# A change to a kernel

A Trainium2 kernel in raw Bass. Each change is traced through the code before it is run; then its result is given, and at the end why.

## The inputs

From the reference program:

~~~python
D_MODEL = 1024
BATCH = 1
SEQ = 512
DEPTH = 2
HEAD_DIM = 64
ATTN_HEADS = 8
ATTN_KV_HEADS = 2
ATTN_GROUP = ATTN_HEADS // ATTN_KV_HEADS
WINDOW = 128
ATTN_BLOCK = 128
ROPE_THETA = 10000.0
RET_HEADS = 4
RET_DK = 64
RET_DV = 64
RET_CHUNK = 128
GLA_HEADS = 4
GLA_DK = 32
GLA_DV = 64
GLA_CHUNK = 64
GLA_GATE_RANK = 16
GLA_GATE_NORMALIZER = 16.0
EPS = 1e-6
ATTN_W = ATTN_HEADS * HEAD_DIM
RET_W = RET_HEADS * RET_DV
GLA_W = GLA_HEADS * GLA_DV
D_MIX = ATTN_W + RET_W + GLA_W
IN_SIZES = (
    ATTN_HEADS * HEAD_DIM, ATTN_KV_HEADS * HEAD_DIM, ATTN_KV_HEADS * HEAD_DIM, ATTN_W,
    RET_HEADS * RET_DK, RET_HEADS * RET_DK, RET_HEADS * RET_DV, RET_W,
    GLA_HEADS * GLA_DK, GLA_HEADS * GLA_DK, GLA_HEADS * GLA_DV, GLA_W,
    GLA_GATE_RANK,
)
D_IN = sum(IN_SIZES)
IN_SPLITS = [int(s) for s in np.cumsum(IN_SIZES)[:-1]]
Q_BLOCK = 128
LN_EPS = 1e-5
RMS_EPS = 1e-5
N_BUCKETS = 32
MAX_DISTANCE = 2048
N_BIAS_COLS = 16
A_HEADS = 4
A_QK = 64
A_V = 128
D_V = 64
def setup_inputs(seed=0):
    out = dict(first_inputs(seed))
    for name, value in second_inputs(seed + 1).items():
        if name != "x":
            out[name + "_2"] = value
    return out
def setup_inputs(seed=0):
    import zlib
    import numpy as np
    out = dict(_drawn_inputs(seed))
    spreads = {}
    factors = {'pre_norm_gain': 3.238,
     'post_norm_gain': 5.763,
     'attn_sinks': 8.0,
     'gla_gate_b': 8.0,
     'gla_norm_gain': 7.901,
     'ev_lambda_2': 3.077,
     'ev_subln_2': 8.0,
     'od_cmp_pe_2': 7.821,
     'od_q_norm_2': 8.0,
     'od_kv_norm_2': 8.0,
     'ffn_conv_b_2': 8.0}
    for name, (base, spread) in spreads.items():
        noise = np.random.default_rng([zlib.crc32(name.encode()), seed]).standard_normal(out[name].shape)
        drawn = base * np.exp(spread * noise) if base else spread * noise
        out[name] = jnp.asarray(drawn.astype(out[name].dtype))
    for name, factor in factors.items():
        out[name] = (out[name] * factor).astype(out[name].dtype)
    return out
~~~

## The kernel

This version passes the check below. Parts that the changes do not touch are left out, as marked.

~~~python
from contextlib import ExitStack
import numpy as np
import concourse.bass as bass
from concourse import mybir
F32 = mybir.dt.float32
F32R = mybir.dt.float32r
I32 = mybir.dt.int32
ACT = mybir.ActivationFunctionType
ALU = mybir.AluOpType
AX = mybir.AxisListType
P = 128
T = 512
B = 128
NB = T // B
D = 1024
KD = D // P
NEG = -1e30
LAYERS = 2
# ... lines 19 to 23 left out
SLOTS = 4
TILE = T * 4
HSPAN = 896
BUCKETS = 32
WIDEST = 1280
NTILES = 34
# ... lines 30 to 38 left out
def constants():
# ... lines 40 to 43 left out
    for n, half in enumerate((32, 16)):
        for m in range(P):
            if m % (2 * half) < half:
                rot[n, m + half, m] = -1
            else:
                rot[n, m - half, m] = 1
    ones = np.ones((P, P))
# ... lines 51 to 57 stand in the diff
    out["mla_rope"] = np.stack([np.cos(ang), np.sin(ang)], 1)
    j, i = np.arange(P)[:, None], np.arange(T)[None]
    gam = 1 - 2.0 ** (-5 - np.arange(4))
    out["decay"] = np.stack([np.where(i >= j, g ** np.maximum(i - j, 0), 0) / 8 for g in gam], 1)
# ... lines 62 to 79 left out
        self.given, self.taken, self.last = {}, {}, None
        self.job = self.seg = self.turn = self.group = self.sq = self.step = 0
        self.emptied = {"act": 0, "dve": 0}
        self.first = self.depth = self.base = 0
    def signals(self, sem):
        self.given[id(sem)] = self.given.get(id(sem), 0) + 1
        self.last = (sem, self.given[id(sem)])
        return sem
    def after(self, sem, n=1):
        self.taken[id(sem)] = self.taken.get(id(sem), 0) + n
        return self.taken[id(sem)]
# ... lines 91 to 97 left out
def build(nc, io, cst, out, stop=None):
    ctx = ExitStack()
    with ctx:
        ends = {"end": -(-nc.sbuf_base // 32) * 32}
# ... lines 102 to 106 left out
        X = sb("X", [KD, T])
        H = sb("H", [KD, T])
        Z = sb("Z", [NTILES, T])
        BIAS = sb("BIAS", [8 * HSPAN])
        RING = sb("RING", [2 * SLOTS, 8, P])
        S = sb("S", [2, WIDEST])
        E = sb("E", [2, WIDEST])
        ends["end"] += 64
        ET = sb("ET", [2, WIDEST // B, B])
        HI = split("HI", 8, ends["E"] + 2 * TILE)
        LO = split("LO", 8, ends["H"])
# ... lines 118 to 123 left out
        MATS = sb("MATS", [8, P])
        SMALL = sb("SMALL", [1000])
# ... lines 126 to 138 left out
        VEC = sb("VEC", [366])
# ... lines 140 to 143 left out
        IDN, ROT64, ROT32, ONES_D, ONES_64, ONES_128, ONES_384, ONES_256 = (MATS[:, i, :] for i in range(8))
# ... lines 145 to 153 left out
        BMOD, LNG, LNB, CONVB = (VEC[:, c0:c0 + a * n].rearrange("p (a k) -> p a k", a=a)
# ... lines 155 to 165 left out
        WINDOW = BIAS[:, 2560:2816]
# ... lines 167 to 169 left out
        ROPE = BIAS[:, 3584:5632].rearrange("p (a t) -> p a t", a=4)
        GK1 = BIAS[:, 5632:6400]
        BFULL4 = BIAS[:, 0:2048].rearrange("p (h x) -> p h x", h=4)
        BD4 = BIAS[:, 3072:5120].rearrange("p (h x) -> p h x", h=4)
        BWIN = BIAS[:, 2048:3072].rearrange("p (h x) -> p h x", h=4)
# ... lines 175 to 181 stand in the diff
        VC = SMALL[0:31, 576:704].rearrange("p (g d) -> p g d", g=2)
        H1 = SMALL[:, 704:828].rearrange("p (h c) -> p h c", h=2)
        GATES = SMALL[:, 860:956]
        SQ4 = S.rearrange("p a t -> p (a t)")[:, 0:2048].rearrange("p (a t) -> p a t", a=4)
        RS4 = ET.rearrange("p a b q -> p (a b q)")[:, 0:2048].rearrange("p (a t) -> p a t", a=4)
        STAT = S.rearrange("p a t -> p (a t)").rearrange("p (a t) -> p a t", a=5)
        SQS, XSUM, SQSUM, MEAN2 = STAT[:, 0:2, :], STAT[:, 2, :], STAT[:, 3, :], STAT[:, 4, :]
        MEAN = STAT[:, 3, :]
# ... lines 190 to 195 stand in the diff
        PRODUCT = BIAS[:, 6144:6656]
        CMPIN = BIAS[:, 0:1984].rearrange("p (a l c) -> p a l c", a=2, l=16)
        def z(i, n=1):
            return Z[:, i, :] if n == 1 else Z[:, i:i + n, :].rearrange("p a t -> p (a t)")
        def ztok(i, tt, c0, n):
# ... lines 201 to 203 left out
        HOT_CUTS = [(c, min(T, VEC_LEN - c)) for c in range(0, VEC_LEN, T)]
        PAIR_S = S.rearrange("p a t -> p (a t)")[:, 0:1542].rearrange("p (r a t) -> p r a t", r=3, a=2)
        E_FLAT = E.rearrange("p a t -> p (a t)")
        PAIR_ET = ET.rearrange("p a b q -> p (a b q)")[:, 1024:2560].rearrange("p (r a b q) -> p r a b q", r=3, a=2, b=2)
        def pair_e(r, a, n):
# ... lines 209 to 214 stand in the diff
        RET_E = [spare("RETE0", WSPLIT + 4 * TILE, [2, T])[:, :, :], spare("RETE1", WSPLIT + 6 * TILE, [2, T])[:, :, :]]
        GQ_OWN = spare("GQ_OWN", WSPLIT + 6 * TILE, [2, T])
        GQ1, GQ2 = (z(29), GQ_OWN[:, 0, :]), (z(30), GQ_OWN[:, 1, :])
        UNIT_AT, UNIT_BLOCKS = (0, 2560, 3328, 5376, 6912), (3, 0, 2, 1)
        SE = [spare(f"SE{i}", ends["S"] + 4 * UNIT_AT[i], [UNIT_AT[i + 1] - UNIT_AT[i]]) for i in range(4)]
        ET_SLOTS = [spare(f"ETW{i}", WSPLIT + i * TILE, [4, P])[:, :, :] for i in range(8)] \
            + [MROPE[:, i, :].rearrange("p (a q) -> p a q", a=4) for i in range(2)]
        GS, GTMP = [z(31), z(32), z(25), BIAS[:, 6400:6912]], z(33)
        def sem(name):
            return ctx.enter_context(nc.semaphore(name))
        pe_step, act_step, dve_step = sem("pe_step"), sem("act_step"), sem("dve_step")
        pe_met, act_met, dve_met = sem("pe_met"), sem("act_met"), sem("dve_met")
        const_in, x_in, table_out, bias_in, stored = (sem(n) for n in ("const_in", "x_in", "table_out", "bias_in", "stored"))
        sum_ready, mean_ready, msq_ready, mean_sq, var_ready, row_ready, sq_taken, mean_kept = (
            sem(n) for n in ("sum_ready", "mean_ready", "msq_ready", "mean_sq", "var_ready", "row_ready", "sq_taken", "mean_kept"))
        mod_dve = sem("mod_dve")
        first_in, rows_in, c_ready = sem("first_in"), sem("rows_in"), sem("c_ready")
        loaded = [sem(f"loaded{i}") for i in range(SLOTS)]
        mod_loaded = [sem(f"mod_loaded{k}") for k in range(KD)]
        mod_used, mod_rows, mod_columns, hot_in, pos_in, mats_in, mod_rows_dve, mod_added = (
            sem(n) for n in ("mod_used", "mod_rows", "mod_columns", "hot_in", "pos_in", "mats_in", "mod_rows_dve", "mod_added"))
        w_hi, w_split, w_used, hi_ready, lo_ready = (sem(n) for n in ("w_hi", "w_split", "w_used", "hi_ready", "lo_ready"))
        acc_ready, acc_free_act, acc_free_dve = sem("acc_ready"), sem("acc_free_act"), sem("acc_free_dve")
# ... lines 238 to 243 stand in the diff
            sem(f"swa_{n}") for n in ("scores", "free", "max", "exp", "recip", "probs", "turned", "turn_free", "values", "mixed"))
        ret_scores, ret_masked, ret_values, ret_mixed = (sem(f"ret_{n}") for n in ("scores", "masked", "values", "mixed"))
        gla_far, gla_far_free, gla_own, gla_near, gla_weighed, gla_values, gla_mixed, gla_sums = (
            sem(f"gla_{n}") for n in ("far", "far_free", "own", "near", "weighed", "values", "mixed", "sums"))
        conv_ready, gelu_ready, cmp_ready = sem("conv_ready"), sem("gelu_ready"), sem("cmp_ready")
        side_dve, side_act = sem("side_dve"), sem("side_act")
        def cols(w, c0, n, k0=0, nk=KD):
            return (0, n, nk, w[k0 * P:(k0 + nk) * P, c0:c0 + n].rearrange("(k p) n -> p k n", p=P))
        def at(part, d0):
            return (d0,) + part[1:]
        def job(kind, chunks, src, dst, how="copy", by="act", m=P, **more):
            return dict(kind=kind, chunks=chunks, src=src, dst=dst, how=how, by=by, m=m, **more)
        def feat(w, c0, src, dst, m=P, nk=KD, **more):
            chunks = [[cols(w, c0, m, k0, min(8, nk - k0))] for k0 in range(0, nk, 8)]
            return job("F", chunks, src, dst, m=m, **more)
        def followed(jobs, follower):
            got = []
            for n, j in enumerate(jobs):
                got.append(j)
                if n:
                    got.append(follower(jobs[n - 1]))
            got.append(follower(jobs[-1]))
            for n, g in enumerate(got):
# ... lines 267 to 278 stand in the diff
            return HI[:, k, :], LO[:, k, :]
# ... lines 280 to 300 left out
        def between(jobs, others):
# ... lines 302 to 307 left out
            for n, g in enumerate(got):
                if g["kind"] == "C2":
                    g["back"] = n - max(k for k in range(n) if got[k]["kind"] == "C")
                if "of" in g:
                    g["back"] = n - max(k for k in range(n) if got[k] is g["of"])
            return got
        AQ, AK, RQ, RK, AG, RG, GG, GQ, GK, AV, RV, GV, GAT, BT, Q1, Q2, LA, TMP = (
            0, 4, 6, 8, 10, 14, 16, 18, 19, 20, 21, 23, 25, 26, 27, 28, 31, 32)
# ... lines 316 to 330 stand in the diff
            return jobs
        def out_jobs(w, nk, how):
            if how == "copy":
                return [feat(w, 128 * n, src, z(n), nk=nk, n=n) for n in range(KD)]
            return [feat(w, 128 * n, src, X[:, n, :], nk=nk, how="res", by="dve", n=n) for n in range(KD)]
# ... lines 336 to 363 left out
        def cmp_jobs():
            got = []
            for kv in range(2):
                w1 = io["od_cmp_w1_2"][0, kv]
                for h in range(2):
                    got.append(dict(kind="C", by="act", how="gelu", kv=kv, h=h,
                                    chunks=[[cols(w1, 128 * h, P, 0, 8)], [cols(w1, 128 * h, P, 8, 8)]]))
                part = cols(io["od_cmp_w2_2"][0, kv], 0, 64, 0, 2)
                got.append(dict(kind="C2", by="act", how="kct" if kv == 0 else "vc", kv=kv, back=1,
                                chunks=[[part, at(part, 64)] if kv == 0 else [part]]))
# ... lines 374 to 395 left out
        def half(tile, h, t0, n):
            return Z[64 * (h % 2):64 * (h % 2) + 64, tile, t0:t0 + n]
        def hout(tile, h, b):
            return H[64 * (h % 2):64 * (h % 2) + 64, tile, b * B:b * B + B]
        def unit(groups, turns, values, dst, scale, joint=False, diff=False, gates=None, late=False):
# ... lines 401 to 414 left out
        def group(q, k, n, bias, side=False):
# ... lines 416 to 422 left out
        def swa_pairs():
            got = []
            for t in range(4):
                for b in range(NB):
# ... lines 427 to 433 stand in the diff
        MIX_SLOTS = 18
        def block_range(n):
            return range(n // B)
        def even_units():
            got = []
            for h0 in (0, 2):
                for b in UNIT_BLOCKS:
                    n = (b + 1) * B
                    bias = back(BFULL4[:, h0:h0 + 2, :], b * B + 127, n)
# ... lines 443 to 447 left out
            for t in range(2):
                for b in UNIT_BLOCKS:
                    groups, turns, values, c = [], [], [], 0
                    for br, view in ((0, BWIN), (1, BD4), (2, BD16)):
                        k0 = max(0, b - 1) if br == 0 else 0
# ... lines 453 to 463 left out
        def odd_units():
            got = []
            for t in range(4):
                g = t // 2
                for b in UNIT_BLOCKS:
# ... lines 469 to 473 left out
                    bias = back(BFULL8[:, 2 * t:2 * t + 2, :], B * b + 511, n)
# ... lines 475 to 482 left out
                    gates = [GATES[:, b * 24 + br * 8 + 2 * t:b * 24 + br * 8 + 2 * t + 2] for br in range(3)]
                    got.append(unit(groups, [[(a, 0, 31) for a in range(2)]] + fours(turns), values,
                                    H[:, t, b * B:b * B + B], 64 ** -0.5, gates=gates, late=b == 0))
            for t in range(4):
                for b in UNIT_BLOCKS:
# ... lines 488 to 491 left out
                    bias = back(CAUSAL, b * B + 127, n).unsqueeze(1).broadcast_to([P, 2, n])
# ... lines 493 to 557 left out
        def split_chunks():
            c, landed, n_jobs, n_used, got = 0, [0] * SLOTS, 0, 0, []
            for s, l in stages:
                n_jobs += BANKS.get(s, 0)
                for j in jobs_of(s, l):
                    for i, parts in enumerate(j["chunks"]):
                        landed[c % SLOTS] += 16 * len(parts)
                        if j["kind"] == "F":
                            last = i == len(j["chunks"]) - 1
                            n_used += not last
# ... lines 568 to 574 stand in the diff
        C_IN = 16 * 3
        ROWS_IN = 16 * sum(len(g) for g in VECTORS[1:])
        block = ctx.enter_context(nc.Block())
        @block.gpsimd
        def _(pool):
            n_const = [0]
            def load(dst, src):
                n_const[0] += 1
                pool.dma_start(dst, src).then_inc(const_in, 16)
# ... lines 584 to 593 stand in the diff
                load(DECAY, cst["decay"])
                load(UPPER, cst["upper"])
                load(WINDOW, cst["window"])
                load(SUBM, cst["sub"])
                load(HEADS, cst["heads"])
# ... lines 599 to 601 left out
        def _(sp):
            freed = []
            n_jobs, n_split, n_mod = 0, 0, KD + 3
            w_mod = io["w_mod"][0]
            sp.dma_start(XIN[:, 0:2, :], io["x"][0, 0:2 * P, :].rearrange("(b p) n -> p b n", p=P)).then_inc(x_in, 16)
# ... lines 607 to 613 left out
            for s, l in stages:
                js = jobs_of(s, l)
                n_jobs += BANKS.get(s, 0)
                for n, j in enumerate(js):
                    for parts in j["chunks"]:
# ... lines 619 to 623 left out
                        if j["kind"] == "M":
# ... lines 625 to 627 left out
                            continue
                        for d0, m, nk, part in parts:
                            sp.dma_start(RING[:, c % SLOTS, 0:nk, d0:d0 + m], part).then_inc(loaded[c % SLOTS], 16)
                        if j["kind"] == "F":
                            n_split += 1
# ... lines 633 to 639 stand in the diff
                    sp.dma_start(out.rearrange("(b p) n -> p b n", p=P)[:, :, k * P:k * P + 2 * P],
                                 XIN[:, :, k * P:k * P + 2 * P]).then_inc(stored, 16)
                sp.wait_ge(stored, 16 * KD // 2)
        @block.tensor
        def _(pe):
            me = Side()
            mm = nc.tensor.matmul
# ... lines 647 to 650 left out
            def begin(by):
                if me.job >= me.depth:
                    pe.wait_ge(*freed[me.job - me.depth])
# ... lines 654 to 658 left out
            def slot(parts):
                c = at_chunk[0] % SLOTS
                landed[c] += 16 * len(parts)
                pe.wait_ge(loaded[c], landed[c])
                at_chunk[0] += 1
                return RING[:, c], parts[0][2]
# ... lines 665 to 694 left out
            def last_sums(mean, squares):
                if mean:
                    pe.wait_ge(*freed[-1])
                    mm(MEAN_PS, ONES_D, X[:, KD - 1, :], start=False, stop=True).then_inc(me.signals(mean_ready), 1)
                pe.wait_ge(sq_ready, squares + KD)
                mm(MSQ_PS, ONES_D, SQS[:, (KD - 1) % 2, :], start=False, stop=True).then_inc(me.signals(msq_ready), 1)
            def square_sum(k, ring, squares):
                pe.wait_ge(sq_ready, squares + k + 1)
                mm(MSQ_PS, ONES_D, ring[:, k % 2, :], start=(k == 0), stop=(k == KD - 1)) \
                    .then_inc(me.signals(sq_taken if k < KD - 1 else msq_ready), 1)
            def linear(jobs, n_inputs, tail=None, meet=None, lag=LAG, at_step=None, also=None):
                n_taken, jobs = 0, list(jobs)
                if n_inputs > 1 and all(j["kind"] == "F" and j["chunks"][0][0][2] == n_inputs for j in jobs[0:2]):
# ... lines 708 to 713 stand in the diff
                        pe.wait_ge(*freed[me.job - 1 - j["back"]])
                    if j["kind"] == "R":
                        ins = mm(bank, j["rot"], j["of"]["dst"], start=True, stop=True)
                    elif j["kind"] == "V":
                        tile, m = j["of"]["dst"], j["of"].get("m", P)
                        for b in range(NB):
                            ins = nc.tensor.transpose(bank[:, b * m:b * m + m], tile[:, b * B:b * B + B], IDN[0:m, 0:m])
                    elif j["kind"] == "F":
                        k, total = 0, sum(parts[0][2] for parts in j["chunks"])
                        for parts in j["chunks"]:
                            nk, i2 = parts[0][2], at_split[0] % 2
# ... lines 725 to 728 left out
                            for i in range(nk):
                                if meet and j is jobs[0] and k == NF - 4:
                                    pe.wait_ge(act_met, meet)
                                    pe.wait_ge(dve_met, meet)
# ... lines 733 to 738 left out
                                ins = products(bank, i2, i, k, k == total - 1, j["src"])
# ... lines 740 to 745 stand in the diff
                        for a, parts in enumerate(j["chunks"]):
                            w, nk = slot(parts)
                            for i in range(nk):
                                k = 8 * a + i
                                ins = mm(bank[:, 0:62], w[:, i, :], CMPIN[:, j["kv"], k, :], start=(k == 0), stop=(k == 15))
                    elif j["kv"] == 0:
                        w, nk = slot(j["chunks"][0])
                        for i in range(2):
                            ins = mm(bank[:, 0:62], w[:, i, :], H1[:, i, :], start=(i == 0), stop=(i == 1))
                    else:
                        w, nk = slot(j["chunks"][0])
# ... lines 757 to 772 left out
            def attention(units):
# ... lines 774 to 782 left out
                def turn(u, i):
# ... lines 784 to 819 left out
            def swa_lane(l):
# ... lines 821 to 827 left out
                def turn(i):
# ... lines 829 to 851 left out
                for i in range(MIX_SLOTS):
                    if i + 1 < len(todo):
                        scores(i + 1)
                    if 0 <= i - 1 < len(todo):
                        turn(i - 1)
                    if i >= 2:
                        values(i - 2)
# ... lines 859 to 868 stand in the diff
                    bank = begin("act")
                    for a in range(NB):
                        ins = mm(bank[:, a * B:T], z(LA)[:, a * B:a * B + B], UPPER[:, 0:T - a * B], start=(a == 0),
# ... lines 872 to 911 left out
                def far(qb):
                    for jb in range(qb):
                        pe.wait_ge(*used[-2])
                        k0 = (0, 0, 128, 384)[qb] + jb * B
# ... lines 916 to 1104 left out
        def _(act):
# ... lines 1106 to 1109 left out
            def take():
                me.emptied_by("act")
                act.wait_ge(acc_ready, me.job)
                return PS[:, me.bank(), :]
            def square(dst, src, k, used):
                if k >= 2:
                    act.wait_ge(*used)
                fn(dst, src, ACT.Square).then_inc(me.signals(sq_ready), 1)
            def rstd(dst, src, eps):
                fn(dst, src, ACT.Ln, bias=eps).then_inc(me.signals(act_step), 1)
                act.wait_ge(*me.last)
                fn(dst, dst, ACT.Exp, scale=-0.5).then_inc(me.signals(rstd_ready), 1)
            def shifted(tiles, bias, split=True):
                for k, t in enumerate(tiles):
                    act.wait_ge(normed, me.after(normed))
# ... lines 1125 to 1131 stand in the diff
                        act.wait_ge(normed, me.after(normed))
                    fn(HI[:, k, :], t, ACT.Copy).then_inc(me.signals(hi_ready), 1)
            def hankel(view, vec, c0, start):
# ... lines 1135 to 1138 left out
            n_bias, n_hi, at_split, chunks = [0], [0], [0], split_chunks()
            def weights(upto):
                while n_hi[0] < min(upto, len(chunks)):
                    raw, landed, _, _ = chunks[n_hi[0]]
                    act.wait_ge(*landed)
                    if n_hi[0] >= 2:
                        act.wait_ge(*chunks[n_hi[0] - 2][3])
                    fn(WHI[n_hi[0] % 2][:, 0:raw.shape[1], :], raw, ACT.Copy).then_inc(w_hi, 1)
                    n_hi[0] += 1
            def gelu(n):
# ... lines 1149 to 1155 stand in the diff
                for i, j in enumerate(jobs):
                    if late is not None and 2 <= i < 2 + KD:
                        shifted_late(i - 2, *late)
                    for _ in j["chunks"] if j["kind"] == "F" else []:
                        at_split[0] += 1
# ... lines 1161 to 1166 stand in the diff
                        me.emptied_by(j["by"])
                        if tail is not None and j["kind"] == "F":
                            if j["n"] == KD - 1:
                                act.preload_act_table(ACT.Ln)
                            act.wait_ge(acc_free_dve, me.emptied["dve"])
# ... lines 1172 to 1176 left out
                    how, m = j["how"], j.get("m", P)
                    if tail is not None:
                        square(SQS[:, j["n"] % 2, :], bank, j["n"], (sq_used, reused(tail, j["n"])))
                    if how == "copy" and "scale" in j:
# ... lines 1181 to 1186 stand in the diff
                        fn(j["dst"][0:64, :], bank[0:64, :], ACT.Copy).then_inc(me.signals(act_step), 1)
                        fn(j["dst"][64:128, 0:T - 1], bank[64:128, 1:T], ACT.Copy).then_inc(me.signals(acc_free_act), 1)
                    elif how == "sigmoid":
                        fn(j["dst"], bank[0:m, :], ACT.Sigmoid).then_inc(me.signals(acc_free_act), 1)
                    elif how == "turned":
                        fn(j["to"], bank[:, 0:j["to"].shape[1]], ACT.Copy).then_inc(me.signals(acc_free_act), 1)
                    elif how == "gelu":
                        act.wait_ge(*me.last)
                        fn(H1[:, j["h"], :], bank[:, 0:62], ACT.Gelu_apprx_tanh).then_inc(me.signals(acc_free_act), 1)
                    elif how == "kct":
                        fn(KCT, bank[:, 0:62], ACT.Copy).then_inc(me.signals(acc_free_act), 1)
                    elif how == "vc":
                        fn(VC, bank[0:31, 0:128].rearrange("p (g d) -> p g d", g=2), ACT.Copy) \
                            .then_inc(me.signals(acc_free_act), 1)
# ... lines 1201 to 1393 left out
            for n_met, (s, l) in enumerate(stages, 1):
# ... lines 1395 to 1405 left out
                if s == "mod":
# ... lines 1407 to 1424 left out
                    for group in VECTORS[1:]:
                        c0, n = group[0][0], sum(n for _, n, _ in group)
# ... lines 1427 to 1488 left out
                if s != "mix":
                    act.wait_ge(pe_met, n_met)
                    act.wait_ge(dve_met, n_met)
        @block.vector
        def _(dve):
            me = Side()
            tt, ts, stt = nc.vector.tensor_tensor, nc.vector.tensor_scalar, nc.vector.scalar_tensor_tensor
            def take():
                me.emptied_by("dve")
                dve.wait_ge(acc_ready, me.job)
                return PS[:, me.bank(), :]
            def rope(j):
                bank, d = take(), j["of"]["dst"]
                dve.wait_ge(*me.last)
                tt(RT, bank, j["sin"], ALU.mult).then_inc(me.signals(acc_free_dve), 1)
                dve.wait_ge(*me.last)
# ... lines 1505 to 1510 stand in the diff
                tt(SQSUM, SQS[:, 0, :] if n == 2 else SQSUM, SQS[:, (n - 1) % 2, :], ALU.add) \
# ... lines 1512 to 1517 left out
            def centred(k):
                dve.wait_ge(*me.last)
                tt(X[:, k, :], X[:, k, :], MEAN, ALU.subtract).then_inc(me.signals(dve_step), 1)
            def low(k, t, bias):
                dve.wait_ge(hi_ready, me.after(hi_ready))
                if bias is None:
                    tt(LO[:, k, :], t, HI[:, k, :], ALU.subtract).then_inc(me.signals(lo_ready), 1)
# ... lines 1525 to 1536 left out
            n_lo, at_split, chunks = [0], [0], split_chunks()
            def weights(upto):
                while n_lo[0] < min(upto, len(chunks)):
                    raw, i2 = chunks[n_lo[0]][0], n_lo[0] % 2
                    nk = raw.shape[1]
# ... lines 1542 to 1544 left out
            def linear(jobs, l, tail=None, hold=False):
                n, upto = 0, at_split[0] + sum(len(j["chunks"]) for j in jobs if j["kind"] == "F") if hold else len(chunks)
                weights(at_split[0] + 1)
                for j in jobs:
# ... lines 1549 to 1553 left out
                    if j["kind"] == "C" and j["kv"] == 0 and j["h"] == 0:
                        dve.wait_ge(acc_free_act, me.emptied["act"])
                        dve.wait_ge(bias_in, BIAS_IN["odd_in"])
                        for kv in range(2):
                            for g in range(2):
# ... lines 1559 to 1561 left out
                                tt(CMPIN[:, kv, :, 31 * g:31 * g + 31], win,
                                    PLACE[:, kv, :].unsqueeze(2).broadcast_to([P, 16, 31]), ALU.add) \
# ... lines 1564 to 1571 stand in the diff
                            tap = [CONVW[:, l, i, a:a + 1] for i in range(3)] + [CONVB[:, l, a:a + 1]]
                            dve.wait_ge(*me.last)
                            ts(c, g[:, 2:T + 2], tap[2], tap[3], ALU.mult, ALU.add).then_inc(me.signals(dve_step), 1)
                            dve.wait_ge(*me.last)
                            stt(c, g[:, 1:T + 1], tap[1], c, ALU.mult, ALU.add).then_inc(me.signals(dve_step), 1)
                            dve.wait_ge(*me.last)
                            stt(c, g[:, 0:T], tap[0], c, ALU.mult, ALU.add).then_inc(me.signals(conv_ready), 1)
# ... lines 1579 to 1663 left out
            def swa_lane(l):
# ... lines 1665 to 1680 left out
                for i in range(MIX_SLOTS):
                    if i < len(todo):
                        scaled(i)
                    yield
                    if i < len(todo):
# ... lines 1686 to 1697 stand in the diff
                    dve.wait_ge(*me.last)
                    stt(z(TMP), z(LA), -1.0, z(LA), ALU.mult, ALU.max).then_inc(me.signals(gla_to_act), 1)
                    dve.wait_ge(*me.last)
                    ts(z(LA), z(LA), 0.0, None, ALU.min).then_inc(me.signals(dve_step), 1)
                def log_decays():
                    dve.wait_ge(gla_act, me.after(gla_act))
                    dve.wait_ge(*me.last)
                    tt(z(LA), z(LA), z(TMP), ALU.subtract).then_inc(me.signals(gla_to_pe), 1)
# ... lines 1706 to 1715 left out
                def decays():
# ... lines 1717 to 1725 left out
                    k0 = 0
# ... lines 1727 to 1733 left out
                def decayed():
# ... lines 1735 to 1738 left out
                    k0 = 0
# ... lines 1740 to 1772 left out
                def weigh(qb):
# ... lines 1774 to 1787 left out
                    tt(GS[qb], GS[qb], GTMP, ALU.add).then_inc(me.signals(gla_weighed), 1)
                def modulated(g):
                    quads, layer, n0 = GROUPS[l][g]
# ... lines 1791 to 1797 stand in the diff
                gate_logits()
# ... lines 1799 to 1873 left out
            def angles():
# ... lines 1875 to 1877 left out
                for n in range(2):
# ... lines 1879 to 1894 left out
                    ts(c, c, float(np.pi / 2), None, ALU.add).then_inc(me.signals(side_dve if n else dve_step), 1)
            for n_met, (s, l) in enumerate(stages, 1):
                me.begins(*((1, 7) if s == "mix" else (2, 6) if s == "mod" else (4 if s in LINEAR or s == "even_sub" else 2,)))
                if s == "mod":
                    me.emptied_by("act")
                    nc.vector.memset(ONE, 1.0).then_inc(me.signals(dve_step), 1)
                    nc.vector.memset(SEL, 0.0).then_inc(me.signals(dve_step), 1)
# ... lines 1902 to 1907 stand in the diff
                    dve.wait_ge(*me.last)
                    nc.vector.memset(TABLE[32:33, :], NEG).then_inc(me.signals(side_dve), 1)
                    for k in range(KD):
                        bank = take()
                        nc.vector.tensor_copy(X[:, k, :], bank).then_inc(me.signals(acc_free_dve), 1)
# ... lines 1913 to 1971 left out
                else:
                    if s == "up":
                        dve.wait_ge(*me.last)
                        nc.vector.memset(GPAD[:, :, 0:2], 0.0).then_inc(me.signals(dve_step), 1)
# ... lines 1976 to 1981 stand in the diff
                                stt(H[:, k, :], X[:, k, :], GA[:, k:k + 1], RS, ALU.mult, ALU.mult) \
# ... lines 1983 to 2046 left out
def kernel(**inputs):
# ... lines 2048 to 2050 left out
    arrays, io, cst = {}, {}, {}
    for name in _INS:
        a = np.ascontiguousarray(inputs[name])
        arrays["in_" + name] = a
        io[name] = nc.dram_tensor("in_" + name, a.shape, mybir.dt.from_np(a.dtype), kind="ExternalInput").ap()
    for name, a in constants().items():
        arrays["cst_" + name] = a
        cst[name] = nc.dram_tensor("cst_" + name, a.shape, F32, kind="ExternalInput").ap()
# ... lines 2059 to 2062 left out
~~~

## The check

Each version is built for the chip and then run in the instruction-level simulator with its race detector on. The run must end, and the outputs must be finite and agree with the reference within bounds. A version can fail by a data race, a semaphore race, a deadlock, NaN or inf, wrong values, a read of memory that it has not written, or a refusal by the build. The simulator fills memory that was never written with NaN and refuses most reads of bytes that still belong to an earlier tile.

## Change 1, to the kernel above

~~~diff
--- before.py
+++ after.py
@@ -51,7 +51,8 @@
     pair = np.kron(np.eye(2), np.ones((64, 64))) / 64
     out["mats"] = np.stack([eye, rot[0], rot[1], ones / 1024, pair, ones / 128, ones / 384, ones / 256], 1)
     p = np.arange(P)
-    freq = np.stack([10000.0 ** (-(p % 32) * 2 / 64), 1 / 10000.0 ** ((p % 32) / 31), np.zeros(P) + (p >= 31)], 1)
+    sign = np.where(p % 64 < 32, -1, 1)
+    freq = np.stack([sign * 10000.0 ** (-(p % 32) * 2 / 64), sign / 10000.0 ** ((p % 32) / 31), np.zeros(P) + (p >= 31)], 1)
     out["freq"] = freq
     inv = (f(10000.0) ** (-np.arange(16, dtype=f) / f(16))).astype(f)[p % 16]
     ang = (np.arange(T, dtype=f)[None] * inv[:, None]).astype(f).astype(np.float64)
@@ -175,7 +176,7 @@
         BD16 = BIAS[:, 5120:7168].rearrange("p (h x) -> p h x", h=4)
         BFULL8 = BIAS[:, :].rearrange("p (h x) -> p h x", h=8)
         TABLE = SMALL[0:33, 0:16]
-        GWB = [SMALL[0:17, 32 + 128 * l:160 + 128 * l] for l in range(LAYERS)]
+        GWB = [SMALL[:, 32 + 128 * l:160 + 128 * l] for l in range(LAYERS)]
         LAMP = SMALL[:, 600:856]
         CAUSAL = SMALL[:, 0:512]
         KCT = SMALL[:, 512:574]
@@ -190,6 +191,7 @@
         SQM2 = STAT[:, 2:5:2, :]
         MEAN_PS, MSQ_PS = PS[:, 4, :], PS[:, 5, :]
         RT = S[:, 1, 512:1024]
+        HALVES = [STAT[:, i, :] for i in range(4)]
         GPAD = S[:, 0, 0:1032].rearrange("p (a t) -> p a t", a=2)
         GELUED = S[:, 1, 0:1024].rearrange("p (a t) -> p a t", a=2)
         CONVED = E[:, 0, 0:1024].rearrange("p (a t) -> p a t", a=2)
@@ -209,6 +211,7 @@
             return E_FLAT[:, 257 * (2 * r + a):257 * (2 * r + a) + n]
         def spare(name, offset, shape):
             return nc.alloc_sbuf_tensor_at(name, [P] + shape, F32, offset=offset)
+        HI32 = spare("HI32", ends["E"] + 2 * TILE, [8, T])
         WSPLIT = ends["RING"] + SLOTS * 2 * TILE
         GPROD = [spare("GPROD0", ends["E"] + 1544 * 4, [16, P])[:, :, :], spare("GPROD1", WSPLIT, [16, P])[:, :, :]]
         GK2 = [spare("GKEY0", ends["MROPE"], [8, P])[:, :, :], spare("GKEY1", WSPLIT + 4 * TILE, [8, P])[:, :, :]]
@@ -238,6 +241,7 @@
         at_scores, at_free, at_max, at_exp, at_probs, at_turned, at_turn_free, at_values, at_mixed = (
             sem(f"at_{n}") for n in ("scores", "free", "max", "exp", "probs", "turned", "turn_free", "values", "mixed"))
         sq_ready, sq_used, rstd_ready, normed = sem("sq_ready"), sem("sq_used"), sem("rstd_ready"), sem("normed")
+        halves_used, gates_open, x_shifted = sem("halves_used"), sem("gates_open"), sem("x_shifted")
         gla_to_act, gla_to_pe, gla_act = sem("gla_to_act"), sem("gla_to_pe"), sem("gla_act")
         keys_to_exp, keys_exp, keys_ready = (sem(n) for n in ("keys_to_exp", "keys_exp", "keys_ready"))
         swa_scores, swa_free, swa_max, swa_exp, swa_recip, swa_probs, swa_turned, swa_turn_free, swa_values, swa_mixed = (
@@ -267,12 +271,17 @@
                 if "of" in g:
                     g["back"] = n - max(k for k in range(n) if got[k] is g["of"])
             return got
+        def quarters(w, c0, m, dst, reads, **more):
+            return job("G", [[cols(w, c0, m)]], None, dst, m=m, reads=reads, **more)
         def turned_jobs(jobs):
             return followed(jobs, lambda j: dict(kind="V", chunks=[], of=j, by="act", how="turned",
                                                  to=j.get("to", j["dst"])))
         def twice(w, c0, src, dst, **more):
             part = cols(w, c0, 64)
             return job("F", [[part, at(part, 64)]], src, dst, **more)
+        def turned_halves(jobs, cos, sin):
+            return followed([dict(j, how="halves") for j in jobs],
+                            lambda j: dict(kind="N", chunks=[], of=j, cos=cos, sin=sin, by="dve", how="turn"))
         def with_rope(jobs, rot, cos, sin):
             return followed(jobs, lambda j: dict(kind="R", chunks=[], of=j, rot=rot, cos=cos, sin=sin, by="dve"))
         def src(k):
@@ -316,15 +325,15 @@
         RET_SQ, RET_RS, GLA_SQ, GLA_RS = Z[:, RQ:RQ + 2, :], Z[:, RK:RK + 2, :], Z[:, Q1:Q1 + 2, :], Z[:, GQ:GQ + 2, :]
         def first_jobs(l):
             w = io["w_in"][l]
-            jobs = with_rope([feat(w, 128 * i, src, z(AQ + i)) for i in range(4)]
-                             + [twice(w, 512 + 64 * g, src, z(AK + g)) for g in range(2)],
-                             ROT64, ROPE[:, 0, :], ROPE[:, 1, :])
-            jobs += with_rope([feat(w, 1280 + 128 * i, src, z(RQ + i)) for i in range(4)],
-                              ROT64, ROPE[:, 2, :], ROPE[:, 3, :])
+            jobs = turned_halves([feat(w, 128 * i, src, z(AQ + i)) for i in range(4)]
+                                 + [feat(w, 512, src, z(AK), swapped=z(AK + 1))], ROPE[:, 0, :], ROPE[:, 1, :])
+            jobs += turned_halves([feat(w, 1280 + 128 * i, src, z(RQ + i)) for i in range(4)],
+                                  ROPE[:, 2, :], ROPE[:, 3, :])
             jobs += turned_jobs([feat(w, 640, src, z(AV))] + [feat(w, 1792 + 128 * i, src, z(RV + i)) for i in range(2)]
                                 + [feat(w, 2560 + 128 * i, src, z(GV + i)) for i in range(2)])
             jobs += [feat(w, 2304, src, z(GQ), scale=32 ** -0.5), feat(w, 2432, src, z(GK))]
-            jobs += [feat(w, 3072, src, Z[0:16, GAT, :], m=16)]
+            jobs += [quarters(w, 3072, 16, z(GAT), [HI32[:, k, :] for k in range(KD)] + [H[:, k, :] for k in range(KD)],
+                              how="gates", l=l)]
             jobs += [feat(w, 768 + 128 * i, src, z(AG + i), how="silu") for i in range(4)]
             jobs += [feat(w, 2048 + 128 * i, src, z(RG + i), how="silu") for i in range(2)]
             jobs += [feat(w, 2816 + 128 * i, src, z(GG + i), how="silu") for i in range(2)]
@@ -427,7 +436,7 @@
                     k0 = max(0, b - 1)
                     n = (b + 1 - k0) * B
                     got.append(dict(t=t, b=b, n=n, q=[half(AQ + t, h, b * B, B) for h in range(2)],
-                                    k=[half(AK + t // 2, h, k0 * B, n) for h in range(2)], bias=WINDOW[:, 2 * B - n:2 * B],
+                                    k=[half(AK + (t // 2 + h) % 2, h, k0 * B, n) for h in range(2)], bias=WINDOW[:, 2 * B - n:2 * B],
                                     values=[ztok(AV, kb, 64 * (t // 2), 64) for kb in range(k0, b + 1)]))
             return got
         RET_STEPS = [(t, jb) for t in range(2) for jb in range(NB)]
@@ -568,7 +577,7 @@
                             got.append((RING[:, c % SLOTS, 0:parts[0][2], :], (loaded[c % SLOTS], landed[c % SLOTS]), c,
                                         (acc_ready, n_jobs + 1) if last else (w_used, n_used)))
                         c += 1
-                    n_jobs += j["kind"] != "M"
+                    n_jobs += j["kind"] not in ("M", "N")
             return got
         N_CONST = [0]
         BIAS_IN = {"even_mix": 16 * 4, "odd_in": 16 * 6, "odd_up": 16 * 6, "odd_mix": 16 * 7}
@@ -584,10 +593,12 @@
             pool.dma_start(HOT, cst["onehot"]).then_inc(hot_in, 16)
             pool.dma_start(TABLE[0:32, :], io["rel_bias_2"]).then_inc(hot_in, 16)
             pool.wait_ge(pe_met, 1)
+            pool.wait_ge(dve_met, 1)
             with nc.allow_non_contiguous_dma(reason="small operands, a feature to a partition"):
                 for l in range(LAYERS):
                     load(SINKS[:, 8 * l:8 * l + 8], io["attn_sinks"][l].partition_broadcast(P))
-                    load(GWB[l][0:16, :], io["gla_gate_w"][l])
+                    for a in range(4):
+                        load(GWB[l][32 * a:32 * a + 16, :], io["gla_gate_w"][l])
                     load(GWB[l][16:17, :], io["gla_gate_b"][l:l + 1])
                     for a in range(2):
                         load(GLAG[64 * a:64 * a + 64, l:l + 1], io["gla_norm_gain"][l].rearrange("(p o) -> p o", o=1))
@@ -633,7 +644,7 @@
                             freed.append((w_split, n_split))
                         else:
                             freed.append((acc_ready, n_jobs + 1))
-                    n_jobs += j["kind"] != "M"
+                    n_jobs += j["kind"] not in ("M", "N")
             if not stop:
                 for k in range(0, KD, 2):
                     sp.wait_ge(row_ready, k + 2)
@@ -708,6 +719,8 @@
                     first_two(jobs[0:2], n_inputs, lag, at_step, also)
                     n_taken, jobs = n_inputs, jobs[2:]
                 for j in jobs:
+                    if j["kind"] == "N":
+                        continue
                     bank = begin(j["by"])
                     m = j.get("m", P)
                     if "back" in j:
@@ -740,6 +753,15 @@
                                 k += 1
                             if k < total:
                                 ins.then_inc(me.signals(w_used), 1)
+                    elif j["kind"] == "G":
+                        w, nk = slot(j["chunks"][0])
+                        if s == "odd_in":
+                            pe.wait_ge(x_shifted, 2 * KD)
+                        n = len(j["reads"])
+                        for k0 in range(0, n, 4):
+                            for q in range(4):
+                                ins = mm(bank[32 * q:32 * q + m, :], w[:, (k0 + q) % nk, 0:m], j["reads"][k0 + q],
+                                         start=(k0 == 0), stop=(k0 == n - 4))
                     elif j["kind"] == "C":
                         if j["kv"] == 0 and j["h"] == 0:
                             pe.wait_ge(cmp_ready, me.after(cmp_ready))
@@ -859,10 +881,9 @@
                     yield
             def state_lane(l):
                 def gate_logits():
-                    pe.wait_ge(gla_to_pe, me.after(gla_to_pe))
                     bank = begin("dve")
                     for tt in range(NB):
-                        ins = mm(bank[:, tt * B:tt * B + B], Z[0:17, GAT, tt * B:tt * B + B], GWB[l], start=True, stop=True)
+                        ins = mm(bank[:, tt * B:tt * B + B], Z[:, GAT, tt * B:tt * B + B], GWB[l], start=True, stop=True)
                     done(ins)
                 def running_sums():
                     pe.wait_ge(gla_to_pe, me.after(gla_to_pe))
@@ -1125,7 +1146,7 @@
                     fn(HI[:, k, :] if split else t, t, ACT.Identity, bias=bias(k), scale=1.0).then_inc(me.signals(hi_ready), 1)
             def shifted_late(k, n, lows):
                 act.wait_ge(lo_ready, lows + k + 1)
-                fn(X[:, k, :], X[:, k, :], ACT.Identity, bias=LNB[:, n, k:k + 1], scale=1.0).then_inc(me.signals(act_step), 1)
+                fn(X[:, k, :], X[:, k, :], ACT.Identity, bias=LNB[:, n, k:k + 1], scale=1.0).then_inc(me.signals(x_shifted), 1)
             def inputs(tiles, added=False, first=0):
                 for k, t in enumerate(tiles, first):
                     if added:
@@ -1149,7 +1170,7 @@
                 act.wait_ge(conv_ready, n_gelu[0] + 1)
                 n_gelu[0] += 1
                 fn(GELUED[:, n % 2, :], CONVED[:, n % 2, :], ACT.Gelu_apprx_tanh).then_inc(me.signals(gelu_ready), 1)
-            n_gelu = [0]
+            n_gelu, n_halves = [0], [0]
             def linear(jobs, l, tail=None, late=None, hold=False):
                 n, upto = 0, at_split[0] + sum(len(j["chunks"]) for j in jobs if j["kind"] == "F") if hold else len(chunks)
                 weights(at_split[0] + 1)
@@ -1161,6 +1182,8 @@
                         m = at_split[0]
                         if m < len(chunks) and chunks[m][2] - chunks[m - 1][2] <= SLOTS:
                             weights(min(m + 1, upto))
+                    if j["kind"] == "N":
+                        continue
                     if j["by"] != "act":
                         if j["how"] == "gate" if j["kind"] == "F" else False:
                             gelu(n - 1)
@@ -1181,6 +1204,20 @@
                         fn(j["dst"], bank[0:m, :], ACT.Copy, scale=j["scale"]).then_inc(me.signals(acc_free_act), 1)
                     elif how == "copy":
                         fn(j["dst"], bank[0:m, :], ACT.Copy).then_inc(me.signals(acc_free_act), 1)
+                    elif how == "halves":
+                        if n_halves[0] >= 4:
+                            act.wait_ge(halves_used, n_halves[0] - 3)
+                        to = HALVES[n_halves[0] % 4]
+                        n_halves[0] += 1
+                        for q in range(4):
+                            other = 32 * (q ^ 1)
+                            fn(to[32 * q:32 * q + 32, :], bank[other:other + 32, :], ACT.Copy).then_inc(me.signals(act_step), 1)
+                        fn(j["dst"], bank, ACT.Copy).then_inc(me.signals(acc_free_act), 1)
+                    elif how == "gates":
+                        act.wait_ge(gates_open, j["l"] + 1)
+                        for q in range(4):
+                            r = slice(32 * q, 32 * q + m)
+                            fn(j["dst"][r, :], bank[r, :], ACT.Copy).then_inc(me.signals(act_step if q < 3 else acc_free_act), 1)
                     elif how == "silu":
                         fn(j["dst"], bank, ACT.Silu).then_inc(me.signals(acc_free_act), 1)
                     elif how == "shift":
@@ -1505,6 +1542,21 @@
                 tt(d, d, j["cos"], ALU.mult).then_inc(me.signals(dve_step), 1)
                 dve.wait_ge(*me.last)
                 tt(d, d, RT, ALU.add).then_inc(me.signals(dve_step), 1)
+            def turned_by_halves(j):
+                d, to = j["of"]["dst"], HALVES[n_halves[0] % 4]
+                n_halves[0] += 1
+                dve.wait_ge(acc_free_act, j["of"]["evicted"])
+                dve.wait_ge(*me.last)
+                tt(to, to, j["sin"], ALU.mult).then_inc(me.signals(dve_step), 1)
+                tt(d, d, j["cos"], ALU.mult).then_inc(me.signals(dve_step), 1)
+                dve.wait_ge(*me.last)
+                if "swapped" in j["of"]:
+                    for a in range(2):
+                        r, o = slice(64 * a, 64 * a + 64), slice(64 - 64 * a, 128 - 64 * a)
+                        tt(j["of"]["swapped"][o, :], d[r, :], to[r, :], ALU.add).then_inc(me.signals(dve_step), 1)
+                    dve.wait_ge(*me.last)
+                tt(d, d, to, ALU.add).then_inc(me.signals(halves_used), 1)
+            n_halves = [0]
             def squared(n, squares):
                 dve.wait_ge(sq_ready, squares + n)
                 dve.wait_ge(*me.last)
@@ -1564,8 +1616,12 @@
                                     .then_inc(me.signals(cmp_ready if kv + g == 2 else dve_step), 1)
                     if tail is not None and j["kind"] == "F" and j["n"] >= 2:
                         squared(j["n"], tail)
+                    if j["kind"] == "N":
+                        turned_by_halves(j)
+                        continue
                     if j["by"] != "dve":
                         me.emptied_by(j["by"])
+                        j["evicted"] = me.emptied["act"]
                         if j["how"] == "conv":
                             dve.wait_ge(acc_free_act, me.emptied["act"])
                             g, c, a = GPAD[:, n % 2, :], CONVED[:, n % 2, :], j["j"]
@@ -1686,12 +1742,6 @@
                         recips(i)
                     yield
             def state_lane(l):
-                def gate_input():
-                    nc.vector.tensor_copy(GTMP[0:16, :], z(GAT)[0:16, :]).then_inc(me.signals(dve_step), 1)
-                    dve.wait_ge(*me.last)
-                    nc.vector.memset(z(GAT)[0:32, :], 1.0).then_inc(me.signals(dve_step), 1)
-                    dve.wait_ge(*me.last)
-                    nc.vector.tensor_copy(z(GAT)[0:16, :], GTMP[0:16, :]).then_inc(me.signals(gla_to_pe), 1)
                 def gate_logits():
                     bank = take()
                     nc.vector.tensor_copy(z(LA), bank).then_inc(me.signals(acc_free_dve), 1)
@@ -1791,7 +1841,6 @@
                     dve.wait_ge(mod_columns, 16 + group_count(l, g))
                     m, b = (x[:, n0:n0 + 4 * quads].rearrange("p (j n) -> p n j", n=4) for x in (MOD[layer], BMOD[:, layer, :]))
                     tt(m, PS[:, 7, 0:4 * quads].rearrange("p (n j) -> p n j", j=quads), b, ALU.add).then_inc(me.signals(mod_added), 1)
-                gate_input()
                 yield
                 masked(0)
                 yield
@@ -1902,6 +1951,7 @@
                     dve.wait_ge(*me.last)
                     for j in range(4):
                         nc.vector.memset(SEL[32 * j:32 * j + 1, j:j + 1], 1.0).then_inc(me.signals(dve_step), 1)
+                    nc.vector.memset(SMALL[:, 32:288], 0.0).then_inc(me.signals(dve_step), 1)
                     nc.vector.memset(EPS6, 1e-6).then_inc(me.signals(dve_step), 1)
                     nc.vector.memset(EPS5, 1e-5).then_inc(me.signals(dve_step), 1)
                     dve.wait_ge(hot_in, 32)
@@ -1976,6 +2026,7 @@
                     if s in ("odd_in", "odd_up"):
                         dve.wait_ge(bias_in, BIAS_IN[s])
                     if s == "proj":
+                        nc.vector.memset(z(GAT), 1.0).then_inc(me.signals(gates_open), 1)
                         for k in range(KD + 1):
                             if k < KD:
                                 dve.wait_ge(*me.last)
~~~

### Trace

1. The diff, hunk by hunk.
- `freq` columns 0 and 1 gain `sign`, -1 where `p % 64 < 32`.
- `GWB[l]` grows from 17 to 128 partitions, `SMALL` columns 32..287 for both layers.
- `HALVES` is `STAT[:, 0..3]`, `S` flat 0..2047. `HI32` is an F32 view at the offset of `HI`.
- New semaphores are `halves_used`, `gates_open` and `x_shifted`.
- New job kinds are "G" (4 partial sums in one bank) and "N" (DVE only, no bank). `first_jobs` uses both; AK becomes one 128-column job with `swapped`.
- `swa_pairs` picks keys by `(t // 2 + h) % 2`.
- `n_jobs` skips "N" in two places. The pool waits `dve_met` 1 and loads four copies of `gla_gate_w`.
- PE gets the "N" skip, the "G" branch and a gate matmul over 128 rows without its `gla_to_pe` wait.
- `shifted_late` signals `x_shifted`. ACT gets the "halves" and "gates" branches.
- DVE gets `turned_by_halves` and `evicted`, loses `gate_input`, and gains memsets of `SMALL[:, 32:288]` and `z(GAT)`.

2. Rotation values. The old matrix has `rot[n, m + half, m] = -1` for `m % 64 < 32`, so out[m] = -in[m+32], otherwise in[m-32]. The new ACT copy with q=0 reads `bank[32:64]` into `to[0:32]`; q=1 reads `bank[0:32]`; q=2 reads 96..127; q=3 reads 64..95. Multiplication by sin of a negated angle supplies the minus for rows 0..31 and 64..95. The cosine is even, so the sign should not matter to it. The range reduction of the angles stands in left-out lines 1879 to 1894; only the last, `ts(c, c, float(np.pi / 2), None, ALU.add)`, is printed. sin(-x + π/2) equals cos x, so this line is sound for either sign. Whether the reduction takes negative angles cannot be settled here.

3. Job order. `followed` yields j0, j1, N0, j2, N1, ..., so `jobs[0:2]` are both "F" and `first_two` still applies. The objects from `dict(j, how="halves")` are the same in the list and in `of`, so `j["of"]["evicted"]` is set when DVE passes j0, before N0. "N" is skipped on PE before `begin`, on ACT before `emptied_by`, on DVE before `emptied_by`, and in both `n_jobs` counts. Bank counts agree. Does an "N" upset `back` of the V jobs? Their `back` is computed inside `turned_jobs`, whose list holds only F and V, so it does not.

4. The ring `HALVES`. ACT job 0 writes slot 0 without a wait; job 4 waits `halves_used` >= 1, which N0 gives; job 8 waits 5, given by N4, the user of slot 0 before it. Layer 1 begins at n=9, slot 1, waiting for 6; 9 are already there. DVE counts `n_halves` in the same order. Deadlock? ACT at job 4 needs N0, which DVE issues after passing j1 and which waits only for j0's eviction. ACT issues that eviction, and the weight splitting of jobs 0 to 3, before job 4. No cycle.

5. Data order in a turn. ACT does four copies on `act_step`, then `fn(j["dst"], bank, ACT.Copy)` on `acc_free_act`. DVE waits `acc_free_act` at `evicted`. The four earlier writes rest on ACT completing in order; the Trainium skill's TensorE page calls ACT strict FIFO, and the unchanged shift branch also frees its bank on the second of two reads. `tt(to...)` and `tt(d...)` are followed by `dve.wait_ge(*me.last)` whose `dve_step` count includes both. The two swapped adds precede another wait, then d is updated in place. Sound.

6. What else lives in `HALVES`? `SQS` is slots 0 and 1. The squares of the norm are read by PE before the first products, and ACT writes slot 0 only after `acc_ready` of the first linear job, which needs all eight normalised inputs. Those reads are finished. `RT`, flat 1792..2303, overlaps slot 3, but its R jobs are gone from this stage.

7. Keys. `AK` holds group 0 in rows 0..63 and group 1 in 64..127; `AK + 1` holds the reverse: a=0 writes `[64:128]` from `[0:64]`. For t=0: h=0 reads AK rows 0..63, group 0; h=1 reads AK+1 rows 64..127, group 0. For t=2: h=0 reads AK+1 rows 0..63, group 1; h=1 reads AK rows 64..127, group 1. Right. Both inputs of each add start in one quadrant, so the Trainium skill's warning on Vector inputs from different quadrants is not met.

8. "G". The chunk is 8 k-tiles of 16 columns. k0 runs 0, 4, 8, 12; q=0 uses weights 0, 4, 0, 4 against `HI32` 0 and 4, then `H` 0 and 4. q=3 uses 3, 7, 3, 7. `LO` sits at `ends["H"]`, so `H` holds the low parts and the quarters sum to w·(HI+LO). Does a `start` at q=1 clear q=0? The Trainium skill's PSUM page gives the zero region as bank by written quadrants, so four starts at rows 0, 32, 64, 96 stay apart. All four stops fall at k0=12, and completion is in PE order. Rows 16..31 of each quadrant are never read.

9. "G" ordering. Earlier F jobs waited for HI and LO. The branch waits `x_shifted` only in "odd_in", where no printed job uses "G". The ring slot is freed by `(acc_ready, n_jobs + 1)`. The split look-ahead now spans 2 from GK to AG, within `SLOTS` = 4. The chunk at c+2 needs the slot of c-2, already split. No hang.

10. Gate tile. DVE sets `z(GAT)` to 1.0 and raises `gates_open` to l+1; ACT waits for it, then overwrites rows 32q..32q+15. Row 16 stays 1 and meets the bias; the remaining rows meet zeros of `GWB`. Quarter rows meet copies of the weight, giving the full logit. Every row is written, so no NaN enters. The stage barrier orders ACT's write before the mix, where PE reads without a wait. One `gla_to_pe` signal and one wait were removed, so the next wait for sums still pairs with `log_decays`' signal. `GS[2]` is `z(25)`, the same tile, reused only after the logits are taken.

11. `GWB` loads. `memset(SMALL[:, 32:288], 0.0)` runs in "mod"; the pool now waits `dve_met` 1 before loading. Could DVE in "mod" wait for a load behind that wait? `hot_in` comes from DMAs issued before it; the source of the other loads DVE needs there is left out. `TABLE` uses columns 0..15, untouched. Other tenants of rows 17..127 in those columns during "mod" are not printed.

12. `shifted_late` keeps `me.signals`, so waits on `me.last` follow the new semaphore.

13. No certain fault was found. Unproved remain the angle reduction for negative values and unseen tenants of `SMALL` during "mod". The riskiest new access is DVE's read of `HALVES` after ACT's partition-swapped copies, closed by `dve.wait_ge(acc_free_act, j["of"]["evicted"])`. The forecast is a pass, with wrong values from the angles as the leading alternative.

Verdict before the run: it passes the check (chance of passing: 84 in 100).

### Result

The version read memory that it had not written, or went out of bounds.

~~~text
RuntimeError: Attempt to read data for sbuf tensor HI32_70 (id: 27) accessed memory that's potentially conflicting with
  - HI_57 (line 107, 
~~~

## Trying a fix

The message, cut after "line 107,", says that a read through `HI32_70` touched bytes that conflict with `HI_57`. Change 1 added `HI32` at `ends["E"] + 2 * TILE`, the offset of `HI`, with the same 8 * 2048 bytes. ACT writes those bytes as `HI[:, k, :]`; then the "G" matmul reads `j["reads"][0]`, which is `HI32[:, 0, :]`, a tensor that nothing wrote. The bytes still belong to `HI`. The second half of `reads` has the same slip: DVE writes `LO`, placed at `ends["H"]`, while "G" reads `H`. A repair has to read each part through the tensor that wrote it, as F32 beside the F32 weights of `RING`. Likely `split` makes F32R tensors, so views of `HI` and `LO` with their dtype reinterpreted serve; changing their allocation would also disturb `products`.

~~~diff
--- before.py
+++ after.py
@@ -212,5 +212,4 @@
         def spare(name, offset, shape):
             return nc.alloc_sbuf_tensor_at(name, [P] + shape, F32, offset=offset)
-        HI32 = spare("HI32", ends["E"] + 2 * TILE, [8, T])
         WSPLIT = ends["RING"] + SLOTS * 2 * TILE
         GPROD = [spare("GPROD0", ends["E"] + 1544 * 4, [16, P])[:, :, :], spare("GPROD1", WSPLIT, [16, P])[:, :, :]]
@@ -333,5 +332,5 @@
                                 + [feat(w, 2560 + 128 * i, src, z(GV + i)) for i in range(2)])
             jobs += [feat(w, 2304, src, z(GQ), scale=32 ** -0.5), feat(w, 2432, src, z(GK))]
-            jobs += [quarters(w, 3072, 16, z(GAT), [HI32[:, k, :] for k in range(KD)] + [H[:, k, :] for k in range(KD)],
+            jobs += [quarters(w, 3072, 16, z(GAT), [part[:, k, :].bitcast(F32) for part in (HI, LO) for k in range(KD)],
                               how="gates", l=l)]
             jobs += [feat(w, 768 + 128 * i, src, z(AG + i), how="silu") for i in range(4)]
~~~

Both halves of the sum now read the tensors that ACT and DVE wrote, and the order stays `HI` 0 to 7, then `LO` 0 to 7, so the weight index `(k0 + q) % nk` still fits. No wait or count changes. The new risk is whether the reinterpreted view is accepted and keeps its owner. Faults that the first one hid may show: the range reduction of negative angles, or an unprinted tenant of `HALVES`. A pass is somewhat likelier than not. Chance of passing: 66 in 100.

The patched version passed the check.

The run confirms that reading `HI` and `LO` under their own names passes; the patched version was not run on a chip. It changes no address, order or wait, so it only quiets the check, and it gives up nothing. That `split` makes F32R tensors was a guess at left-out lines. "a tensor that nothing wrote" holds for the printed lines. The `LO` half was not tested alone.

## Why change 1 failed

The rule is the check's own: most reads of bytes that still belong to another tensor are refused, whatever their values. Before the change, the gate input was an "F" job whose `src(k)` returns `HI[:, k, :], LO[:, k, :]`, the names written. Bytes and waits are the same in the failed and the patched version, so by the code only the checker objects; no chip run shows it.

The trace in hindsight. Step 1 called `HI32` "an F32 view at the offset of `HI`". It is no view: `spare` returns `nc.alloc_sbuf_tensor_at(...)`, a new tensor. Step 8 checked the arithmetic of the reads and the zero regions of the starts, and never asked under which name the bytes were written. The lines that write `HI[:, k, :]` and `LO[:, k, :]`, set beside a read list holding neither name, would have shown it. Step 8 itself noted that `LO` sits at `ends["H"]`, the same slip a second time. Step 9 argued order alone, and step 13 named another access as riskiest.

Step 5 leaned on strict FIFO for completion of the four earlier ACT copies; the Trainium skill's TensorE page states it of the queue, which is weaker. The doubt over negative angles is answered for the simulator: the patched version keeps the signed `freq` and passes.

To carry over. When a change reads a tensor that shares bytes with another, whether it is new from `alloc_sbuf_tensor_at` or already there, look for the name under which those bytes were last written; if it is the other tensor's, this check refuses most such reads, while a `bitcast` of the written tensor passes.
